# A change to a kernel

A Trainium2 kernel in raw Bass. Each change is traced through the code before it is run; then its result is given, and at the end why.

## The inputs

From the reference program:

~~~python
D_MODEL = 1024
BATCH = 1
SEQ = 256
DEPTH = 2
DEC_BATCH = 8
DEC_SEQ = 8
PAST_LEN = 1024
PAGE_SIZE = 128
N_EVEN = (DEPTH + 1) // 2
N_ODD = DEPTH // 2
H_A = 8
DK_A = 32
DV_A = 64
QK_A = H_A * 2 * DK_A
W_A = H_A * DV_A
A_COLS = 2 * QK_A + W_A
H_B = 8
N_B = 64
W_B = H_B * N_B
LORA_W = 64
LORA_A = 64
LORA_G = 128
B_COLS = 3 * W_B + LORA_W + LORA_A + LORA_G
IN_COLS_EVEN = A_COLS + B_COLS
MIX_EVEN = W_A + W_B
CHUNK = 128
G_C = 8
E_C = 2 * D_MODEL
CG = E_C // G_C
D_FF = 2816
N_EXPERTS = 8
TOP_K = 2
D_FF_E = 1408
Q_BLOCK = 128
RMS_EPS = 1e-6
LN_EPS = 1e-5
LNX_EPS = 64e-5
NEG_INF = -1e30
kernel_name = 'hybrid_diffattn_rwkv7_gmlp_moe_step'
~~~

The reference program's inputs, by name, type and shape:

~~~text
x_prompt: float32 [1, 256, 1024]
x_sample: float32 [8, 8, 1024]
cache_k: float32 [1, 80, 128, 8, 64]
cache_v: float32 [1, 80, 128, 8, 64]
state_wkv: float32 [1, 8, 8, 64, 64]
state_shift: float32 [1, 8, 1792]
page_table: int32 [8, 8]
c_prompt: float32 [1, 1024]
c_sample: float32 [8, 1024]
w_mod: float32 [2, 1024, 6144]
b_mod: float32 [2, 6144]
norm1_g: float32 [2, 1024]
norm2_g: float32 [2, 1024]
final_g: float32 [1024]
w_in_e: float32 [1, 1024, 3328]
w_out_e: float32 [1, 1024, 1024]
lam_q1: float32 [1, 32]
lam_k1: float32 [1, 32]
lam_q2: float32 [1, 32]
lam_k2: float32 [1, 32]
subln_g: float32 [1, 64]
mu_b: float32 [1, 1792]
w0: float32 [1, 512]
w_up: float32 [1, 64, 512]
a0: float32 [1, 512]
a_up: float32 [1, 64, 512]
g_up: float32 [1, 128, 512]
k_k: float32 [1, 512]
k_a: float32 [1, 512]
r_k: float32 [1, 8, 64]
lnx_g: float32 [1, 512]
lnx_b: float32 [1, 512]
w_in_o: float32 [1, 1024, 4096]
lnv_g: float32 [1, 2048]
lnv_b: float32 [1, 2048]
w_s: float32 [1, 8, 128, 128]
b_s: float32 [1, 8, 128]
w_out_o: float32 [1, 2048, 1024]
ffn_gate: float32 [1, 1024, 2816]
ffn_up: float32 [1, 1024, 2816]
ffn_down: float32 [1, 2816, 1024]
router_w: float32 [1, 1024, 8]
router_b: float32 [1, 8]
exp_gate: float32 [1, 8, 1024, 1408]
exp_up: float32 [1, 8, 1024, 1408]
exp_down: float32 [1, 8, 1408, 1024]
~~~

## The kernel

This version passes the check below. Parts that the changes do not touch are left out, as marked.

~~~python
import math
from contextlib import ExitStack
import concourse.bass as bass
import numpy as np
from concourse import mybir
F32 = mybir.dt.float32
F32R = mybir.dt.float32r
I32 = mybir.dt.int32
ALU = mybir.AluOpType
ACT = mybir.ActivationFunctionType
AX = mybir.AxisListType
ds = bass.ds
P = 128
D = 1024
KT = D // P
TP, NB, DS = 256, 8, 8
# ... lines 17 to 24 left out
EC, GC, CHUNK = 2048, 8, 128
DFF, DFE, NE = 2816, 1408, 8
FT, FE = DFF // P, DFE // P
RING = 4
SLOT = 22 * P
CAP = 128
# ... lines 31 to 39 left out
N_IN_O, N_OUT_O, N_EXP = 16, 8, FE + 4
# ... lines 41 to 47 left out
G_OUT_O = G_IN_O + N_IN_O
G_EXP = G_OUT_O + N_OUT_O
DONE0 = RING
READ0 = 2
S_IN_E = 0
S_GU = S_IN_E + N_IN_E
# ... lines 54 to 59 stand in the diff
    def at(self, name, turn=0):
        return turn * len(self.names) + (self.base + self.names.index(name) + 1)
def by_four(eng, n, body):
    full = n // RING
    if full > 1:
        with eng.Fori(0, full) as i:
            for k in range(RING):
                body(i * RING + k, k, i)
    elif full:
        for k in range(RING):
            body(k, k, 0)
    for k in range(n % RING):
        body(full * RING + k, k, full)
# ... lines 73 to 121 left out
def program(nc, ctx, a, o):
    def sb(name, shape, dt=F32):
        return ctx.enter_context(nc.sbuf_tensor(name, shape, dt))
    def sem(name):
        return ctx.enter_context(nc.semaphore(name))
    ring = sb("ring", [P, RING, SLOT])
# ... lines 128 to 135 left out
    cst, at = {}, 0
# ... lines 137 to 154 left out
    def split_tensor(name, at, *shape):
        assert at + int(np.prod(shape)) <= n_arena
        with ExitStack() as place:
            if at:
                place.enter_context(nc.sbuf_tensor(f"below_{name}", [P, at], F32))
            return place.enter_context(nc.sbuf_tensor(name, [P, *shape], F32R))
    hid_hi, hid_lo = (split_tensor(n, x * FT * T, FT, T) for x, n in enumerate(("hid_hi", "hid_lo")))
# ... lines 162 to 170 left out
    um_hi, um_lo = (split_tensor(n, at_um + x * (EC // P) * T, EC // P, T)
                    for x, n in enumerate(("um_hi", "um_lo")))
    ps = ctx.enter_context(nc.psum_tensor("ps", [P, 8, 512], F32))
    class Area:
        def __init__(self, at=0):
            self.at = at
        def take(self, *shape):
            n = int(np.prod(shape))
            v = arena[:, self.at:self.at + n]
            self.at += n
            assert self.at <= n_arena, (self.at, n_arena)
            if len(shape) == 2:
                v = v.rearrange("p (a b) -> p a b", b=shape[1])
            elif len(shape) == 3:
                v = v.rearrange("p (a b c) -> p a b c", b=shape[1], c=shape[2])
            return v
    ident, block64 = cst["ident"], cst["block64"]
# ... lines 188 to 190 left out
    landed = [sem(f"weights_landed{s}") for s in range(RING)]
    chunk_done, chunk_read = sem("chunk_done"), sem("chunk_read")
# ... lines 193 to 198 left out
    def wait_weights(eng, g0, k, i):
        eng.wait_ge(landed[slot(g0, k)], 16 * (use(g0, k, i) + 1))
    def wait_psum(eng, g0, c):
        eng.wait_ge(chunk_read, c + (g0 + 1))
    def wait_done(eng, g0, c):
        eng.wait_ge(chunk_done, c + (g0 + 1 + DONE0))
# ... lines 205 to 208 left out
    hi_ready, lo_ready = sem("weights_hi"), sem("weights_lo")
    def parts(s0, k, kt, n, stride=SLOT):
        at = ((s0 + k) % 2) * stride
        return [wsplit[:, x + at:x + at + kt * n].rearrange("p (k n) -> p k n", n=n)
                for x in (0, 2 * stride)]
    def split_hi(eng, copy, g0, s0, c, k, i, kt, n, stride=SLOT):
        wait_weights(eng, g0, k, i)
        eng.wait_ge(chunk_done, c + (g0 - 1 + DONE0))
        copy(parts(s0, k, kt, n, stride)[0], slot_view(g0, k, kt, n)).then_inc(hi_ready, 1)
    def split_lo(eng, g0, s0, c, k, i, kt, n, stride=SLOT):
        eng.wait_ge(hi_ready, c + (s0 + 1))
        hi, lo = parts(s0, k, kt, n, stride)
        eng.tensor_tensor(lo, slot_view(g0, k, kt, n), hi.bitcast(F32), ALU.subtract
                          ).then_inc(lo_ready, 1)
    def split_both(dve, g0, s0, n_chunks, kt, n, stride=SLOT):
        def body(c, k, i):
            split_hi(dve, nc.vector.tensor_copy, g0, s0, c, k, i, kt, n, stride)
            split_lo(dve, g0, s0, c, k, i, kt, n, stride)
        by_four(dve, n_chunks, body)
    def act_copy(out, in_):
        return nc.scalar.activation(out, in_, ACT.Copy)
    def split_hi_all(act, g0, s0, n_chunks, kt, n, stride=SLOT):
        by_four(act, n_chunks, lambda c, k, i: split_hi(act, act_copy, g0, s0, c, k, i, kt, n, stride))
    def split_lo_all(pool, g0, s0, n_chunks, kt, n, stride=SLOT):
        by_four(pool, n_chunks, lambda c, k, i: split_lo(pool, g0, s0, c, k, i, kt, n, stride))
    def three_passes(out, w, x, first, last):
        for p, (u, v) in enumerate(((w[0], x[0]), (w[0], x[1]), (w[1], x[0]))):
            mm = nc.tensor.matmul(out, u, v, start=first and p == 0, stop=last and p == 2)
        return mm
    silu_ready, modrow_ready, mod_turned, mod_ready = (
        sem("silu_ready"), sem("modrow_ready"), sem("mod_turned"), sem("mod_ready"))
    def mod_tensor(pe, g0, u, unit):
        pe.wait_ge(silu_ready, 1)
        pe.wait_ge(mod_ready, unit + 1)
        for k in range(4):
            wait_weights(pe, g0, k, u)
            if k == 0:
                pe.wait_ge(chunk_read, RING * u + (g0 + READ0))
# ... lines 247 to 252 left out
            mm.then_inc(chunk_done, 1)
# ... lines 254 to 257 left out
    def mod_scalar(act, g0, u, unit):
        act.wait_ge(chunk_done, RING * u + (g0 + RING + DONE0))
        act.wait_ge(mod_ready, unit + 1)
        nc.scalar.activation(modrow[:, :], ps[:, 5, 0:2 * P], ACT.Copy).then_inc(chunk_read, 4)
# ... lines 262 to 287 left out
        for kt in range(KT):
# ... lines 289 to 291 left out
    def norm_vector(dve, n, layer, sc, sh, mod_count):
# ... lines 293 to 311 left out
        else:
# ... lines 313 to 320 left out
            last = nc.vector.tensor_tensor(
                hs, hs, modT[:, layer, sh:sh + KT, 1:NC_].unsqueeze(3).to_broadcast(full), ALU.add)
        if n < 3:
# ... lines 324 to 326 left out
            last = nc.vector.tensor_tensor(hx_lo[:, :, :], hT[:, :, :], hx_hi[:, :, :].bitcast(F32),
# ... lines 328 to 344 left out
    def columns_tensor(pe, g0, n, kt, tiles, rhs, first_wait):
        first_wait(pe)
        def body(c, k, i):
            wait_weights(pe, g0, k, i)
            wait_psum(pe, g0, c)
            w = slot_view(g0, k, kt, tiles * P)
            for t in range(tiles):
                for q in range(kt):
                    mm = nc.tensor.matmul(ps[:, pbank(g0, k) + t, 0:T], w[:, q, t * P:t * P + P],
                                          rhs[:, q, :], start=q == 0, stop=q == kt - 1)
            mm.then_inc(chunk_done, 1)
        by_four(pe, n, body)
    def columns_split(pe, g0, s0, n, kt, tiles, x, first_wait, stride=SLOT):
        first_wait(pe)
        def body(c, k, i):
            pe.wait_ge(lo_ready, c + (s0 + 1))
            wait_psum(pe, g0, c)
            w = parts(s0, k, kt, tiles * P, stride)
            for t in range(tiles):
                for q in range(kt):
                    mm = three_passes(ps[:, pbank(g0, k) + t, 0:T],
                                      [v[:, q, t * P:t * P + P] for v in w],
                                      [v[:, q, :] for v in x], q == 0, q == kt - 1)
            mm.then_inc(chunk_done, 1)
        by_four(pe, n, body)
    def residual_vector(dve, g0, n, tiles, layer, gate):
        def body(c, k, i):
            dve.drain()
            wait_done(dve, g0, c)
            for t in range(tiles):
                if t:
                    dve.drain()
                residual_tile(dve, ps[:, pbank(g0, k) + t:pbank(g0, k) + t + 1, :], layer, gate,
                              c * tiles + t, chunk_read if t == tiles - 1 else None)
# ... lines 379 to 386 left out
    def in_e_scalar(act):
        def body(c, k, i):
            wait_done(act, G_IN_E, c)
            nc.scalar.activation(projT[:, ds(2 * c, 2), :],
                                 ps[:, pbank(G_IN_E, k):pbank(G_IN_E, k) + 2, 0:T],
                                 ACT.Copy).then_inc(chunk_read, 1)
# ... lines 393 to 400 left out
    for _ in range(2):
# ... lines 402 to 428 left out
    pa_pe = Steps(sem("pattn_pe"), ["prT0", "prT1", "o0", "o1"], 4)
    pa_dve = Steps(sem("pattn_dve"), ["pr0", "pr1", "values"])
    pa_max, pa_exp = sem("pattn_max"), sem("pattn_exp")
    pa_act = Steps(sem("pattn_act"), ["prTs0", "prTs1", "os0", "os1"], 4)
# ... lines 433 to 455 left out
    def vtok_scalar(act):
        act.wait_ge(vtok_pe, 1)
        nc.scalar.activation(Vtok[:, :, :], ps[:, 0:2, :], ACT.Copy).then_inc(vtok_act, 1)
# ... lines 459 to 504 left out
    def pattn_vector(dve, j, more):
# ... lines 506 to 508 left out
        for b in range(2):
# ... lines 510 to 519 left out
            for h2 in range(2):
                last = nc.vector.scalar_tensor_tensor(
# ... lines 522 to 525 left out
        nc.vector.tensor_copy(Vst[:, :, :], Vtok[:, :, ds(j * P, P)]).then_inc(pa_dve.sem, 1)
# ... lines 527 to 536 left out
    def pattn_scalar(act, j, more):
        for b in range(2):
            act.wait_ge(pa_pe.sem, pa_pe.at(f"prT{b}", j))
            nc.scalar.activation(prPT[b][:, :, :].rearrange("p a k -> p (a k)"),
                                 ps[:, 4 + 3 * b, :], ACT.Copy).then_inc(pa_act.sem, 1)
        for b in range(2):
            act.wait_ge(pa_pe.sem, pa_pe.at(f"o{b}", j))
            nc.scalar.activation(mixT[:, ds(j, 1), b * P:b * P + P],
                                 ps[:, 4 + 3 * b:5 + 3 * b, 0:P], ACT.Copy).then_inc(pa_act.sem, 1)
# ... lines 546 to 550 left out
    sa_dve = [Steps(sem(f"sattn_dve{i}"), ["smax", "cm", "om"]) for i in range(2)]
    sa_pe = [Steps(sem(f"sattn_pe{i}"), ["S", "PT", "O", "F"], 4) for i in range(2)]
    sa_act = [Steps(sem(f"sattn_act{i}"), ["vn", "exp", "pT", "ms"], 4) for i in range(2)]
    def sattn_pages(eng, par, i):
        for g in range(NPG):
            page = eng.value_load(ptab[0:1, ds(i * (2 * NPG) + (par * NPG + g), 1)],
                                  min_val=0, max_val=N_POOL - 1)
            if g == 0:
                eng.wait_ge(sa_pe[par].sem, sa_pe[par].at("S", i) - 4)
# ... lines 560 to 562 left out
        for g in range(NPG):
            page = eng.value_load(ptab[0:1, ds(i * (2 * NPG) + (par * NPG + g), 1)],
                                  min_val=0, max_val=N_POOL - 1)
            if g == 0:
                eng.wait_ge(sa_pe[par].sem, sa_pe[par].at("O", i) - 4)
            eng.dma_start(Vp[par][:, g, :], a["cache_v"][ds(page, 1)].rearrange("o p n -> p (o n)")
                          ).then_inc(v_landed[par], 16)
    def sattn_first_load(sp):
        sp.wait_ge(consts_in, 16 * N_CONST_LOADS)
        sp.wait_ge(shift_done, 1)
        sattn_pages(sp, 0, 0)
    def sattn_load(sp):
        sp.wait_ge(pa_pe.sem, pa_pe.at("o1", 3))
# ... lines 576 to 581 left out
        dve.wait_ge(sa_pe[par].sem, sa_pe[par].at("S", i) - 4)
# ... lines 583 to 588 left out
        dve.wait_ge(sa_pe[par].sem, sa_pe[par].at("S", i))
# ... lines 590 to 663 left out
        act.wait_ge(sa_pe[par].sem, sa_pe[par].at("S", i))
# ... lines 665 to 670 left out
    def sattn_scalar(act, i, more):
        for par in range(2):
# ... lines 673 to 677 left out
            nc.scalar.activation(prTs[par][:, :, :].rearrange("p g n -> p (g n)"),
                                 ps[:, 2 * par, :], ACT.Copy).then_inc(sa_act[par].sem, 1)
# ... lines 680 to 682 left out
            nc.scalar.activation(
                mixT[:, 0:4, ds(i * (2 * DS) + (TP + par * DS), DS)],
                ps[:, 2 * par + 1, 64:64 + 4 * DS].rearrange("p (j s) -> p j s", s=DS),
                ACT.Copy).then_inc(sa_act[par].sem, 1)
    sub = {n: sem(f"subnorm_{n}") for n in ("sq", "sum", "var", "root", "scale", "cast", "done")}
# ... lines 688 to 740 left out
    kv_stored, ones_ready = sem("outputs_stored"), sem("ones_ready")
# ... lines 742 to 748 left out
    def shift_vector(dve):
# ... lines 750 to 756 left out
        for m in range(14):
            last = nc.vector.scalar_tensor_tensor(pb[:, m, :], diff[:, m, :], mu[:, m:m + 1],
# ... lines 759 to 764 left out
    def rwkv_loads(pool):
        pool.wait_ge(sa_pe[0].sem, sa_pe[0].at("O", NB // 2 - 1))
        pool.wait_ge(kv_stored, 32)
        for dst, src in ((waup, a["wa_up"]), (gup, a["g_up"]), (scan_keep, a["scan_keep"]),
                         (S9[:, 1:9, :], a["s_init"])):
            pool.dma_start(dst, src).then_inc(rwkv_in, 16)
# ... lines 771 to 774 left out
    def rwkv_prep_scalar(act):
# ... lines 776 to 778 left out
        act.wait_ge(kv_stored, 32)
# ... lines 780 to 816 left out
    def rwkv_prep_vector(dve):
# ... lines 818 to 853 left out
        nc.vector.tensor_tensor(mixT[:, 0:4, :], mixT[:, 0:4, :], ps[:, 0:4, 0:T], ALU.mult
                                ).then_inc(sub["done"], 1)
# ... lines 856 to 887 left out
    def rtile_vector(dve, part, i):
# ... lines 889 to 918 left out
        for s, src in (("s3", 2), ("s4", 3), ("s5", 1))[:3 - part]:
# ... lines 920 to 939 left out
        def chunk_matrices(cc):
# ... lines 941 to 944 left out
            for q in (0, 64):
                last = nc.vector.tensor_tensor(
# ... lines 947 to 983 left out
        for dst, src, s in ((ex1, cum, -KAPPA), (ex2, cum, KAPPA), (ex3, cumprev, -KAPPA)):
# ... lines 985 to 1017 left out
    def rtile_tensor(pe, part, i):
# ... lines 1019 to 1021 left out
        pe.wait_ge(sub["done"], 1)
        for b, src in ((0, stQ), (1, stK), (2, stB), (3, stV)):
# ... lines 1024 to 1131 left out
        pe.wait_ge(r_dve, D_.at("rw", i))
# ... lines 1133 to 1140 left out
    def rwkv_post_scalar(act):
# ... lines 1142 to 1144 left out
        nc.scalar.activation(gg[:, :, :], ps[:, 0:4, 0:T], ACT.Copy).then_inc(po["g_read"], 1)
# ... lines 1146 to 1227 left out
    def gu_tensor(pe):
        pe.wait_ge(h_ready, 2)
        def body(c, k, i):
            pe.wait_ge(lo_ready, c + (S_GU + 1))
            wait_psum(pe, G_GU, c)
            w = parts(S_GU, k, 2 * KT, P)
            for t in range(2):
                for q in range(KT):
                    mm = three_passes(ps[:, pbank(G_GU, k) + t, 0:T],
                                      [v[:, t * KT + q, :] for v in w],
                                      [hx_hi[:, q, :], hx_lo[:, q, :]], q == 0, q == KT - 1)
            mm.then_inc(chunk_done, 1)
        by_four(pe, N_GU, body)
    def gu_split_first(act):
        act.wait_ge(mix_ready, 1)
        act.wait_ge(kv_stored, 16 * 3)
        split_hi(act, act_copy, G_GU, S_GU, 0, 0, 0, 2 * KT, P)
    def gu_scalar(act):
        def body(c, k, i):
            if not (isinstance(c, int) and c == N_GU - 1):
                c1, k1 = c + 1, k + 1
                split_hi(act, act_copy, G_GU, S_GU, c1, k1, i, 2 * KT, P)
            wait_done(act, G_GU, c)
            act.wait_ge(hid_ready, c + 1)
            nc.scalar.activation(sgate[k % 2], ps[:, pbank(G_GU, k), 0:T], ACT.Silu
                                 ).then_inc(hid_act, 1)
        by_four(act, N_GU, body)
    def gu_vector(dve):
        dve.drain().then_inc(hid_ready, 2)
        def body(c, k, i):
            h = htmp[:, k % 2:k % 2 + 1, :]
            hi = hid_hi[:, ds(c, 1), :]
            dve.wait_ge(hid_act, c + 1)
            nc.vector.tensor_tensor(h, sgate[k % 2].unsqueeze(1),
                                    ps[:, pbank(G_GU, k) + 1:pbank(G_GU, k) + 2, 0:T], ALU.mult
                                    ).then_inc(chunk_read, 1)
            dve.drain()
            nc.vector.tensor_copy(hi, h)
            dve.drain()
            nc.vector.tensor_tensor(hid_lo[:, ds(c, 1), :], h, hi.bitcast(F32), ALU.subtract)
            dve.drain().then_inc(hid_ready, 1)
        by_four(dve, N_GU, body)
    aO = Area(0)
    uT = aO.take(EC // P, T)
# ... lines 1272 to 1290 left out
    def odd_loads(pool):
        pool.wait_ge(x_ready, 3)
        for dst, src in ((lnvg, a["lnv_g"].partition_broadcast(P)),
# ... lines 1294 to 1298 left out
            pool.dma_start(dst, src).then_inc(odd_in, 16)
    def in_o_tensor(pe):
        columns_split(pe, G_IN_O, S_IN_O, 8, KT, 2, (hx_hi, hx_lo), lambda e: e.wait_ge(h_ready, 3),
                      KT * 256)
        def body(c, k, i):
            g0, s0 = G_IN_O + 8, S_IN_O + 8
            pe.wait_ge(lo_ready, c + (s0 + 1))
            wait_psum(pe, g0, c)
            w = parts(s0, k, KT, 2 * P, KT * 256)
            for n in range(3):
                rows = P if n < 2 else TS
                for q in range(KT):
                    mm = three_passes(
                        ps[0:rows, pbank(g0, k) + n // 2, (n % 2) * 256:(n % 2) * 256 + 256],
                        [v[:, q, n * P:n * P + rows] for v in (hx_hi, hx_lo)],
                        [v[:, q, :] for v in w], q == 0, q == KT - 1)
            mm.then_inc(chunk_done, 1)
        by_four(pe, 8, body)
    def in_o_scalar(act):
        def body_u(c, k, i):
            wait_done(act, G_IN_O, c)
            b = pbank(G_IN_O, k)
            nc.scalar.activation(uT[:, ds(2 * c, 2), :], ps[:, b:b + 2, 0:T], ACT.Gelu
                                 ).then_inc(chunk_read, 1)
        by_four(act, 8, body_u)
        act.drain().then_inc(u_ready, 1)
        def body_v(c, k, i):
# ... lines 1326 to 1330 left out
            nc.scalar.activation(vtk[0:TS, 2, ds(c * 256, 256)], ps[0:TS, b + 1, 0:256], ACT.Gelu
                                 ).then_inc(chunk_read, 1)
# ... lines 1333 to 1344 left out
    def v_norm_vector(dve):
# ... lines 1346 to 1352 left out
        def statistics(c):
            dve.wait_ge(chunk_read, G_IN_O + 8 + c + 1 + READ0)
# ... lines 1355 to 1378 left out
        for rows, n in parts_:
            last = nc.vector.scalar_tensor_tensor(aggr[rows, n, 2:3], aggr[rows, n, 0:1], -1.0,
                                                  aggr[rows, n, 1:2], ALU.mult, ALU.mult)
        last.then_inc(lnv_scale, 1)
        for half in range(2):
# ... lines 1384 to 1388 left out
            for n in range(2):
                last = nc.vector.tensor_tensor(vtk[:, n, cols], vtk[:, n, cols], lnvb[:, cols],
# ... lines 1391 to 1400 left out
    def mixed_tensor(pe):
        pe.wait_ge(odd_masked, 1)
        for m in range(EC // P):
            g = m // 2
            if m % (EC // P // 2) == 0:
                pe.wait_ge(v_ready, 1 + m // (EC // P // 2))
                pe.wait_ge(v_ready_sample, 1 + m // (EC // P // 2))
# ... lines 1408 to 1414 left out
    def mixed_vector(dve):
        dve.wait_ge(u_ready, 1)
        for m in range(EC // P):
            dve.wait_ge(mixed_mm, m + 1)
            nc.vector.tensor_tensor(mtmp[:, m % 2, :], ps[:, 4 + m % 4, 0:T], bsB[:, m // 2, :],
                                    ALU.add).then_inc(mixed_rd, 1)
# ... lines 1421 to 1449 stand in the diff
    cmpA = aE.take(3, 64)
    cmpB = aE.take(3, 64)
    beaten = aE.take(3, NE)
    sel = aE.take(3, NE + 1)
    gate = aE.take(3, NE + 1)
    rank = aE.take(3, NE + 1)
    tot = aE.take(NE)
    r1 = aE.take(3)
    r2 = aE.take(3)
    rounds_f = aE.take(2)
    router_in = sem("router_loads")
    rt_pe = Steps(sem("router_pe"), ["logits", "lgtok", "h2a", "h2b", "h2c", "rank"])
    rt_act = Steps(sem("router_act"), ["lgT", "h2a", "h2b", "h2c", "exp"])
    rt_dve = Steps(sem("router_dve"), ["max", "gate", "rounds"])
# ... lines 1464 to 1472 stand in the diff
        pool.dma_start(rbB, a["router_b"].partition_broadcast(P)).then_inc(router_in, 16)
    def router_tensor(pe):
        pe.wait_ge(router_in, 32)
        pe.wait_ge(h_ready, 4)
        for q in range(KT):
            mm = nc.tensor.matmul(ps[0:NE, 0, 0:T], rw[:, q, :], hT[:, q, :], start=q == 0,
# ... lines 1479 to 1481 left out
        for n in range(3):
            rows = P if n < 2 else TS
            mm = nc.tensor.transpose(ps[0:rows, 1, n * NE:n * NE + NE], lgT[0:NE, n * P:n * P + rows],
                                     ident[0:NE, 0:NE])
# ... lines 1486 to 1502 left out
    def router_scalar(act):
        act.wait_ge(rt_pe.sem, rt_pe.at("logits"))
        nc.scalar.activation(lgT[0:NE, :], ps[0:NE, 0, 0:T], ACT.Copy).then_inc(rt_act.sem, 1)
# ... lines 1506 to 1513 left out
    def router_vector(dve):
# ... lines 1515 to 1526 left out
        nc.vector.tensor_tensor(ex[:, :, :], lg[:, :, :], r1.unsqueeze(2).to_broadcast([P, 3, NE]),
                                ALU.subtract).then_inc(rt_dve.sem, 1)
# ... lines 1529 to 1571 left out
    def rounds(eng):
        eng.wait_ge(rt_dve.sem, rt_dve.at("rounds"))
        return eng.value_load(rounds_i[0:1, 0:1], min_val=1, max_val=3)
    def each_expert(eng, body, after_round=None):
        n = rounds(eng)
        with eng.Fori(0, n) as r:
            with eng.Fori(0, NE) as e:
                body(e, r * NE + e)
            if after_round is not None:
                after_round()
    S_BASE = [len([g for g in range(G_EXP) if g % RING == s]) for s in range(RING)]
    def expert_slot(j):
        return (G_EXP + j) % RING
    def expert_use(j, turn):
        s = expert_slot(j)
# ... lines 1587 to 1592 stand in the diff
                rows = P if n < 2 else TS
                mm = nc.tensor.matmul(ps[:, 4 + q // 4, (q % 4) * CAP:(q % 4) * CAP + CAP],
                                      h2tok[0:rows, n, q * P:q * P + P], Psel[0:rows, n, :],
                                      start=n == 0, stop=n == 2)
        mm.then_inc(ex_pe.sem, 1)
    def scatter_tensor(pe, hf, done):
        for q in range(4):
            m = 4 * hf + q
# ... lines 1601 to 1623 stand in the diff
                    scatter_tensor(pe, 1, ex_pe.sem)
                if j == 2:
                    pe.wait_ge(ex_dve.sem, ex_dve.at("accB", t))
                    for n in range(3):
                        rows = P if n < 2 else TS
                        mm = nc.tensor.transpose(ps[:, 6, n * P:n * P + rows], Pgat[0:rows, n, :],
                                                 ident[0:rows, 0:rows])
# ... lines 1631 to 1645 stand in the diff
        pe.wait_ge(last_ye, 1)
        scatter_tensor(pe, 0, last_pe)
        pe.wait_ge(last_acc, 1)
        scatter_tensor(pe, 1, last_pe)
# ... lines 1650 to 1673 stand in the diff
            act.drain().then_inc(ex_act.sem, 1)
        each_expert(act, body)
        act.drain().then_inc(last_ye, 1)
    def select_vector(dve, e):
        for n in range(3):
            nc.vector.tensor_scalar(Psel[:, n, :], cst["iota"], rank[:, n, ds(e, 1)],
                                    sel[:, n, ds(e, 1)], ALU.is_equal, ALU.mult)
        dve.drain()
        for n in range(3):
            last = nc.vector.tensor_scalar(Pgat[:, n, :], Psel[:, n, :], gate[:, n, ds(e, 1)],
# ... lines 1684 to 1688 left out
    def expert_vector(dve):
        nc.vector.memset(ye, 0.0)
        nc.vector.memset(PgT, 0.0)
# ... lines 1692 to 1709 stand in the diff
            dve.drain()
        each_expert(dve, body, after_round)
        dve.wait_ge(last_pe, 1)
        accumulate_vector(0).then_inc(last_acc, 1)
        dve.wait_ge(last_pe, 2)
        accumulate_vector(1)
        dve.drain()
        for m in range(KT):
# ... lines 1718 to 1720 left out
    def load_weights(sp):
        def phase(g0, n, w, c0=0):
            size = w.shape[2]
            def body(c, k, i):
                sp.wait_ge(chunk_done, c + (g0 + 1))
                sp.dma_start(ring[:, slot(g0, k), 0:size],
                             w[ds(c + c0, 1)].rearrange("o p n -> p (o n)")
                             ).then_inc(landed[slot(g0, k)], 16)
            by_four(sp, n, body)
# ... lines 1730 to 1732 left out
        sattn_first_load(sp)
        phase(G_MOD1 + N_MOD_ATTN - 4, 4, a["w_mod"], N_MOD_A + N_MOD_ATTN - 4)
        sattn_load(sp)
        phase(G_MOD1 + N_MOD_ATTN, N_MOD_B - N_MOD_ATTN, a["w_mod"], N_MOD_A + N_MOD_ATTN)
        phase(G_OUT_E, N_OUT_E, a["w_out_e"])
        phase(G_GU, N_GU, a["ffn_gu"])
# ... lines 1739 to 1760 stand in the diff
        (attc, a["attc"]), (lamw[:, :, :].rearrange("p a k -> p (a k)"), a["lamv"].partition_broadcast(P)),
        (ptab[:, :], a["page_table"])]
    N_CONST_LOADS = len(CONST_LOADS) + 1
    block = ctx.enter_context(nc.Block())
    @block.sync
    def _(sp):
        sp.dma_start(cT[:, :, :], a["c_t"]).then_inc(inputs_in, 16)
        sp.dma_start(consts[:, :], a["consts"]).then_inc(inputs_in, 16)
        sp.dma_start(xT[:, :, :], a["x_t"]).then_inc(inputs_in, 16)
        load_weights(sp)
        sp.wait_ge(h_ready, 5)
        sp.dma_start(o["y"], hT[:, :, :]).then_inc(stores, 16)
        sp.wait_ge(stores, 16)
    @block.gpsimd
    def _(pool):
        for dst, src in CONST_LOADS:
            pool.dma_start(dst, src).then_inc(consts_in, 16)
        pool.dma_start(shift_in[:, :, :], a["shift"]).then_inc(consts_in, 16)
        pool.wait_ge(proj_ready, 1)
        pool.dma_start(o["k"], projT[:, 4:8, :]).then_inc(kv_stored, 16)
        pool.dma_start(o["v"], projT[:, 8:12, :]).then_inc(kv_stored, 16)
# ... lines 1782 to 1786 left out
        pool.dma_start(o["wkv"], S9[:, :, :]).then_inc(kv_stored, 16)
        pool.wait_ge(kv_stored, 16 * 3)
        pool.wait_ge(mix_ready, 1)
        split_lo_all(pool, G_GU, S_GU, N_GU, 2 * KT, P)
        split_lo_all(pool, G_DN, S_DN, N_DN, FT, P)
        odd_loads(pool)
        v_norm_sample(pool)
# ... lines 1794 to 1804 stand in the diff
        nc.scalar.activation(cT[:, :, :], cT[:, :, :], ACT.Silu).then_inc(silu_ready, 1)
        norm0 = norm_scalar
        with act.Fori(0, 2) as u:
# ... lines 1808 to 1832 left out
        norm_scalar(act, 2)
        in_o_scalar(act)
        split_hi_all(act, G_OUT_O, S_OUT_O, 2, *out_o_kn)
# ... lines 1836 to 1841 stand in the diff
    @block.vector
    def _(dve):
        nc.vector.memset(ones[:, :], 1.0).then_inc(ones_ready, 1)
        dve.drain().then_inc(mod_ready, 1)
        dve.drain().then_inc(chunk_read, READ0)
# ... lines 1847 to 1876 left out
        residual_vector(dve, G_DN, N_DN, 1, 0, G2)
        norm_vector(dve, 2, 1, SC1, SH1, 12)
        v_norm_vector(dve)
# ... lines 1880 to 1885 stand in the diff
    @block.tensor
    def _(pe):
        pe.drain().then_inc(chunk_done, DONE0)
# ... lines 1889 to 1914 left out
        columns_split(pe, G_DN, S_DN, N_DN, FT, 1, (hid_hi, hid_lo),
                      lambda e: e.wait_ge(hid_ready, N_GU + 2))
        norm_tensor(pe, 2)
# ... lines 1918 to 1924 stand in the diff
        norm_tensor(pe, 4)
def kernel(**inputs):
# ... lines 1927 to 1929 left out
    def tiles(w, cols):
        k, m = w.shape
        return w.reshape(k // P, P, m // cols, cols).transpose(2, 1, 0, 3).reshape(m // cols, P, -1)
    def columns(v):
        return v.reshape(-1, P).T
    x = np.concatenate([n["x_prompt"].reshape(TP, D), n["x_sample"].reshape(TS, D)])
    c = np.concatenate([n["c_prompt"], n["c_sample"], np.zeros((32 - NC_, D), np.float32)])
    k, v = n["cache_k"][0], n["cache_v"][0]
# ... lines 1938 to 1944 stand in the diff
        "consts": np.concatenate(list(const_columns().values()), 1),
        "attc": attention_constants(),
        "scan_keep": scan_mask(),
        "gains": np.stack([columns(g) for g in (n["norm1_g"][0], n["norm2_g"][0], n["norm1_g"][1],
                                                n["norm2_g"][1], n["final_g"])], 1),
        "b_mod": n["b_mod"].reshape(2, 48, P).transpose(2, 0, 1),
        "colsE": np.concatenate(
            [columns(n["mu_b"][0])] + [columns(n[q].reshape(-1)) for q in
             ("w0", "a0", "k_k", "k_a", "r_k", "lnx_g", "lnx_b")]
            + [np.tile(n["subln_g"][0], 2)[:, None]] + [np.zeros((P, 31), np.float32)], 1),
        "lamv": np.stack([n[q][0] for q in ("lam_q1", "lam_k1", "lam_q2", "lam_k2")]).reshape(-1),
        "page_table": n["page_table"].reshape(1, -1),
        "shift": n["state_shift"][0].reshape(NB, 14, P).transpose(2, 1, 0),
# ... lines 1958 to 1960 left out
        "wa_up": np.concatenate([n["w_up"][0], n["a_up"][0]]),
        "g_up": n["g_up"][0],
        "w_mod": n["w_mod"].reshape(2, 4, 2, P, 6, D).transpose(0, 4, 1, 3, 2, 5).reshape(48, P, -1),
        "w_in_e": tiles(n["w_in_e"][0], 256),
        "w_out_e": tiles(n["w_out_e"][0], 256),
        "ffn_gu": gu.reshape(FT, P, -1),
        "ffn_down": tiles(n["ffn_down"][0], P),
        "w_in_o": tiles(wo, 256),
        "lnv_g": n["lnv_g"][0], "lnv_b": n["lnv_b"][0],
        "b_s": np.concatenate([n["b_s"][0], n["b_s"][0], np.tile(n["b_s"][0][:, :DS], (1, NB))], 1).reshape(-1),
        "w_s": ws,
        "w_s8": np.tile(ws[:DS, :, :DS], (NB, 1, NB)),
# ... lines 1973 to 1979 stand in the diff
                "wkv": [P, NC_, 256], "cv": [TS, EC]}
    nc = _bacc.Bacc("TRN2", target_bir_lowering=False, num_devices=1)
# ... lines 1982 to 2001 left out
~~~

## The check

Each version is built for the chip and then run in the instruction-level simulator with its race detector on. The run must end, and the outputs must be finite and agree with the reference within bounds. A version can fail by a data race, a semaphore race, a deadlock, NaN or inf, wrong values, a read of memory that it has not written, or a refusal by the build. The simulator fills memory that was never written with NaN and refuses most reads of bytes that still belong to an earlier tile.

## Change 1, to the kernel above

~~~diff
--- before.py
+++ after.py
@@ -54,6 +54,7 @@
 S_DN = S_GU + N_GU
 S_IN_O = S_DN + N_DN
 S_OUT_O = S_IN_O + N_IN_O
+S_EXP = S_OUT_O + N_OUT_O
 class Steps:
     def __init__(self, sem, names, base=0):
         self.sem, self.names, self.base = sem, names, base
@@ -1421,29 +1422,39 @@
             dve.drain()
             nc.vector.tensor_tensor(uT[:, m, :], uT[:, m, :], mtmp[:, m % 2, :], ALU.mult
                                     ).then_inc(gated, 1)
+        mixed_lo(dve, range(LO_POOL, EC // P), gated_lo_v)
     def mixed_scalar(act):
         act.wait_ge(v_ready_sample, 2)
         for m in range(EC // P):
             act.wait_ge(gated, m + 1)
             nc.scalar.activation(um_hi[:, m, :], uT[:, m, :], ACT.Copy).then_inc(gated_hi, 1)
-    def mixed_pool(pool):
-        for m in range(EC // P):
-            pool.wait_ge(gated_hi, m + 1)
-            pool.tensor_tensor(um_lo[:, m, :], uT[:, m, :], um_hi[:, m, :].bitcast(F32),
-                               ALU.subtract).then_inc(gated_lo, 1)
-    gated, gated_hi, gated_lo = sem("gated"), sem("gated_hi"), sem("gated_lo")
-    aE = Area(0)
+    def mixed_lo(eng, tiles, done):
+        for m in tiles:
+            eng.wait_ge(gated_hi, m + 1)
+            eng.tensor_tensor(um_lo[:, m, :], uT[:, m, :], um_hi[:, m, :].bitcast(F32),
+                              ALU.subtract).then_inc(done, 1)
+    gated, gated_hi = sem("gated"), sem("gated_hi")
+    gated_lo, gated_lo_v = sem("gated_lo_pool"), sem("gated_lo_vector")
+    LO_POOL = 9
+    ESLOTS = 3
+    wexp = split_tensor("wexp", 0, 2 * ESLOTS * SLOT)
+    at_xg = 2 * ESLOTS * SLOT
+    xg_hi, xg_lo = (split_tensor(n, at_xg + x * KT * CAP, KT, CAP)
+                    for x, n in enumerate(("xg_hi", "xg_lo")))
+    at_he = at_xg + 2 * KT * CAP
+    he_hi, he_lo = (split_tensor(n, at_he + x * FE * CAP, FE, CAP)
+                    for x, n in enumerate(("he_hi", "he_lo")))
+    aE = Area(at_he + 2 * FE * CAP)
+    rw = aE.take(KT, NE)
+    rbB = aE.take(NE)
     h2tok = aE.take(3, D)
     acc = aE.take(KT, T)
-    xg = aE.take(KT, CAP)
-    hidE = aE.take(FE, CAP)
-    sgE = [aE.take(CAP) for _ in range(2)]
+    sgE = [aE.take(P) for _ in range(2)]
+    htok = [aE.take(P) for _ in range(2)]
     ye = aE.take(D)
     PgT = aE.take(T)
     Psel = aE.take(3, CAP)
     Pgat = aE.take(3, CAP)
-    rw = aE.take(KT, NE)
-    rbB = aE.take(NE)
     lgT = aE.take(T)
     lg = aE.take(3, NE)
     ex = aE.take(3, NE)
@@ -1464,9 +1475,16 @@
     EX0 = 1
     ex_pe = Steps(sem("expert_pe"), ["scatterA", "scatterB", "turned", "gather"], EX0)
     ex_dve = Steps(sem("expert_dve"), ["accA", "accB", "select"], EX0)
-    ex_act = Steps(sem("expert_act"), ["PgT", "xg", "ye"], EX0)
-    silu_e, hid_e = sem("expert_silu"), sem("expert_hidden")
-    moe_over = sem("experts_over")
+    ex_act = Steps(sem("expert_act"), ["PgT", "xg", "ye"], EX0 + 1)
+    silu_e, mult_e, turn_e = sem("expert_silu"), sem("expert_product"), sem("expert_hidden_turned")
+    hid_hi_e, hid_e = sem("expert_hidden_hi"), sem("expert_hidden")
+    xg_lo_e = sem("expert_gathered_lo")
+    lo_v, lo_g = sem("expert_weights_lo_vector"), sem("expert_weights_lo_gpsimd")
+    def expert_pool(pool):
+        def body(e, t):
+            for j in BY_POOL:
+                expert_lo(pool, j, t, lo_g)
+        each_expert(pool, body)
     def router_loads(pool):
         pool.wait_ge(x_ready, 4)
         pool.dma_start(rw[:, :, :], a["router_w"]).then_inc(router_in, 16)
@@ -1587,6 +1605,31 @@
         per = len([q for q in range(N_EXP) if expert_slot(q) == s])
         before = len([q for q in range(j) if expert_slot(q) == s])
         return turn * per + (S_BASE[s] + before + 1)
+    BY_POOL = (2, 6, 10) + tuple(range(FE, N_EXP))
+    BY_DVE = tuple(j for j in range(N_EXP) if j not in BY_POOL)
+    def chunk_shape(j):
+        return (KT, 2 * P) if j < FE else (FE, 256)
+    def expert_parts(j):
+        kt, n = chunk_shape(j)
+        at = (j % ESLOTS) * SLOT
+        return [wexp[:, x + at:x + at + kt * n].rearrange("p (k n) -> p k n", n=n)
+                for x in (0, ESLOTS * SLOT)]
+    def expert_raw(j):
+        kt, n = chunk_shape(j)
+        return ring[:, expert_slot(j), 0:kt * n].rearrange("p (k n) -> p k n", n=n)
+    def expert_hi(act, j, t):
+        act.wait_ge(landed[expert_slot(j)], 16 * expert_use(j, t))
+        act.wait_ge(chunk_done, N_EXP * t + (G_EXP + j + 1 - ESLOTS + DONE0))
+        act_copy(expert_parts(j)[0], expert_raw(j)).then_inc(hi_ready, 1)
+    def expert_lo(eng, j, t, done):
+        eng.wait_ge(hi_ready, N_EXP * t + (S_EXP + j + 1))
+        hi, lo = expert_parts(j)
+        eng.tensor_tensor(lo, expert_raw(j), hi.bitcast(F32), ALU.subtract).then_inc(done, 1)
+    def wait_parts(pe, j, t):
+        if j in BY_POOL:
+            pe.wait_ge(lo_g, t * len(BY_POOL) + (BY_POOL.index(j) + 1))
+        else:
+            pe.wait_ge(lo_v, t * len(BY_DVE) + (BY_DVE.index(j) + 1))
     def gather_tensor(pe):
         for q in range(KT):
             for n in range(3):
@@ -1601,23 +1644,28 @@
             mm = nc.tensor.matmul(ps[:, 4 + q, 0:T], ye[:, m * P:m * P + P], PgT, start=True,
                                   stop=True)
         mm.then_inc(done, 1)
+    def turn_hidden(pe, j, t):
+        pe.wait_ge(mult_e, FE * t + (j + 1))
+        pe.wait_ge(hid_e, FE * t + (j + 1))
+        nc.tensor.transpose(ps[:, 2 + j % 2, 0:P], htok[j % 2], ident).then_inc(turn_e, 1)
     def expert_tensor(pe):
         pe.wait_ge(ex_dve.sem, EX0)
         gather_tensor(pe)
         def body(e, t):
             pe.wait_ge(ex_act.sem, 3 * t + EX0)
+            pe.wait_ge(xg_lo_e, t + 1)
             for j in range(FE):
-                g = G_EXP + j
-                pe.wait_ge(landed[expert_slot(j)], 16 * expert_use(j, t))
-                pe.wait_ge(chunk_read, N_EXP * t + (g + 1))
-                w = ring[:, expert_slot(j), 0:2 * KT * P].rearrange("p (k n) -> p k n", n=P)
-                for gu in range(2):
-                    for q in range(KT):
-                        mm = nc.tensor.matmul(ps[:, j % 2, gu * CAP:gu * CAP + CAP],
-                                              w[:, gu * KT + q, :], xg[:, q, :], start=q == 0,
-                                              stop=q == KT - 1)
+                wait_parts(pe, j, t)
+                pe.wait_ge(chunk_read, N_EXP * t + (G_EXP + j + 1))
+                w = expert_parts(j)
+                for q in range(KT):
+                    mm = three_passes(ps[:, j % 2, 0:2 * P], (xg_hi[:, q, :], xg_lo[:, q, :]),
+                                      [v[:, q, :] for v in w], q == 0, q == KT - 1)
                 mm.then_inc(chunk_done, 1)
+                if j:
+                    turn_hidden(pe, j - 1, t)
                 if j == 0:
+                    pe.wait_ge(ex_act.sem, 3 * t + (EX0 + 1))
                     scatter_tensor(pe, 0, ex_pe.sem)
                 if j == 1:
                     pe.wait_ge(ex_dve.sem, ex_dve.at("accA", t))
@@ -1631,15 +1679,15 @@
                     mm.then_inc(ex_pe.sem, 1)
             pe.wait_ge(ex_dve.sem, ex_dve.at("select", t))
             gather_tensor(pe)
+            turn_hidden(pe, FE - 1, t)
             pe.wait_ge(hid_e, FE * t + (FE + 2))
             for j in range(4):
-                g = G_EXP + FE + j
-                pe.wait_ge(landed[expert_slot(FE + j)], 16 * expert_use(FE + j, t))
-                pe.wait_ge(chunk_read, N_EXP * t + (g + 1))
-                w = ring[:, expert_slot(FE + j), 0:FE * 256].rearrange("p (k n) -> p k n", n=256)
+                wait_parts(pe, FE + j, t)
+                pe.wait_ge(chunk_read, N_EXP * t + (G_EXP + FE + j + 1))
+                w = expert_parts(FE + j)
                 for q in range(FE):
-                    mm = nc.tensor.matmul(ps[:, 2 + j % 2, 0:256], hidE[:, q, :], w[:, q, :],
-                                          start=q == 0, stop=q == FE - 1)
+                    mm = three_passes(ps[:, 2 + j % 2, 0:256], (he_hi[:, q, :], he_lo[:, q, :]),
+                                      [v[:, q, :] for v in w], q == 0, q == FE - 1)
                 mm.then_inc(chunk_done, 1)
         each_expert(pe, body)
         pe.wait_ge(ye_zero, 1)
@@ -1650,24 +1698,41 @@
     ye_zero, last_ye, last_acc, last_pe = (sem("ye_zero"), sem("last_ye"), sem("last_acc"),
                                            sem("last_scatter"))
     def gathered_scalar(act):
-        nc.scalar.activation(xg[:, :, :].rearrange("p (a k) c -> p a (k c)", a=2), ps[:, 4:6, :],
-                             ACT.Copy).then_inc(ex_act.sem, 1)
+        act_copy(xg_hi[:, :, :].rearrange("p (a k) c -> p a (k c)", a=2), ps[:, 4:6, :]
+                 ).then_inc(ex_act.sem, 1)
+    def gathered_vector(dve, t):
+        dve.wait_ge(ex_act.sem, 3 * t + EX0)
+        hi, lo = (v[:, :, :].rearrange("p (a k) c -> p a (k c)", a=2) for v in (xg_hi, xg_lo))
+        nc.vector.tensor_tensor(lo, ps[:, 4:6, :], hi.bitcast(F32), ALU.subtract
+                                ).then_inc(xg_lo_e, 1)
     def expert_scalar(act):
         act.wait_ge(ex_pe.sem, EX0)
         act.wait_ge(ye_zero, 1)
         gathered_scalar(act)
+        act.drain().then_inc(ex_act.sem, 1)
+        def hidden_hi(j, t):
+            act.wait_ge(turn_e, FE * t + (j + 1))
+            act_copy(he_hi[:, j, :], ps[:, 2 + j % 2, 0:CAP]).then_inc(hid_hi_e, 1)
         def body(e, t):
             for j in range(FE):
+                expert_hi(act, j + 2, t)
                 act.wait_ge(chunk_done, N_EXP * t + (G_EXP + j + 1 + DONE0))
-                act.wait_ge(hid_e, FE * t + (j + 1))
-                nc.scalar.activation(sgE[j % 2], ps[:, j % 2, 0:CAP], ACT.Silu
-                                     ).then_inc(silu_e, 1)
+                act.wait_ge(mult_e, FE * t + (j - 1)) if j > 1 else None
+                nc.scalar.activation(sgE[j % 2], ps[:, j % 2, 0:P], ACT.Silu).then_inc(silu_e, 1)
+                if j:
+                    hidden_hi(j - 1, t)
                 if j == 3:
                     act.wait_ge(ex_pe.sem, ex_pe.at("turned", t))
                     nc.scalar.activation(PgT, ps[:, 6, 0:T], ACT.Copy).then_inc(ex_act.sem, 1)
+            expert_hi(act, FE + 2, t)
             act.wait_ge(ex_pe.sem, ex_pe.at("gather", t))
             gathered_scalar(act)
+            hidden_hi(FE - 1, t)
             for j in range(4):
+                if j == 0:
+                    expert_hi(act, FE + 3, t)
+                elif j < 3:
+                    expert_hi(act, j - 1, t + 1)
                 act.wait_ge(chunk_done, N_EXP * t + (G_EXP + FE + j + 1 + DONE0))
                 nc.scalar.activation(ye[:, j * 256:j * 256 + 256], ps[:, 2 + j % 2, 0:256],
                                      ACT.Copy).then_inc(chunk_read, 1)
@@ -1692,18 +1757,31 @@
         dve.drain().then_inc(ye_zero, 1)
         select_vector(dve, 0)
         dve.drain().then_inc(hid_e, 2)
+        gathered_vector(dve, 0)
+        def hidden_lo(j, t):
+            dve.wait_ge(hid_hi_e, FE * t + (j + 1))
+            nc.vector.tensor_tensor(he_lo[:, j, :], ps[:, 2 + j % 2, 0:CAP],
+                                    he_hi[:, j, :].bitcast(F32), ALU.subtract).then_inc(hid_e, 1)
         def body(e, t):
             for j in range(FE):
+                if j + 2 in BY_DVE:
+                    expert_lo(nc.vector, j + 2, t, lo_v)
                 dve.wait_ge(silu_e, FE * t + (j + 1))
-                nc.vector.tensor_tensor(hidE[:, j, :], sgE[j % 2], ps[:, j % 2, CAP:2 * CAP],
+                nc.vector.tensor_tensor(htok[j % 2], sgE[j % 2], ps[:, j % 2, P:2 * P],
                                         ALU.mult).then_inc(chunk_read, 1)
-                dve.drain().then_inc(hid_e, 1)
+                dve.drain().then_inc(mult_e, 1)
+                if j:
+                    hidden_lo(j - 1, t)
                 if j < 2:
                     dve.wait_ge(ex_pe.sem, ex_pe.at("scatterA" if j == 0 else "scatterB", t))
                     accumulate_vector(j).then_inc(ex_dve.sem, 1)
                 if j == 3:
                     dve.wait_ge(ex_pe.sem, ex_pe.at("turned", t))
                     select_vector(dve, e + 1)
+            hidden_lo(FE - 1, t)
+            gathered_vector(dve, t + 1)
+            for j in range(2):
+                expert_lo(nc.vector, j, t + 1, lo_v)
         def after_round():
             dve.drain()
             nc.vector.tensor_scalar(rank[:, :, :], rank[:, :, :], -float(CAP), None, ALU.add)
@@ -1739,22 +1817,28 @@
         phase(G_DN, N_DN, a["ffn_down"])
         phase(G_IN_O, N_IN_O, a["w_in_o"])
         phase(G_OUT_O, N_OUT_O, a["w_out_o"])
+        def load(j, e, t):
+            s = expert_slot(j)
+            back = [q for q in range(j) if expert_slot(q) == s]
+            if back:
+                need = back[-1] + 1
+            else:
+                need = max([q for q in range(N_EXP) if expert_slot(q) == s][-1] + 1 - N_EXP,
+                           j - RING + 1)
+            sp.wait_ge(chunk_done, N_EXP * t + (G_EXP + DONE0 + need))
+            if j < FE:
+                src, size = a["exp_gu"][ds(e * FE + j, 1)], 2 * KT * P
+            else:
+                src, size = a["exp_down"][ds(e * 4 + (j - FE), 1)], FE * 256
+            sp.dma_start(ring[:, s, 0:size], src.rearrange("o p n -> p (o n)")
+                         ).then_inc(landed[s], 16)
         def body(e, t):
-            for j in range(N_EXP):
-                s = expert_slot(j)
-                back = [q for q in range(j) if expert_slot(q) == s]
-                if back:
-                    need = back[-1] + 1
-                else:
-                    need = max([q for q in range(N_EXP) if expert_slot(q) == s][-1] + 1 - N_EXP,
-                               j - RING + 1)
-                sp.wait_ge(chunk_done, N_EXP * t + (G_EXP + DONE0 + need))
-                if j < FE:
-                    src, size = a["exp_gu"][ds(e * FE + j, 1)], 2 * KT * P
-                else:
-                    src, size = a["exp_down"][ds(e * 4 + (j - FE), 1)], FE * 256
-                sp.dma_start(ring[:, s, 0:size], src.rearrange("o p n -> p (o n)")
-                             ).then_inc(landed[s], 16)
+            for j in range(2, N_EXP):
+                load(j, e, t)
+            for j in range(2):
+                load(j, e + 1, t + 1)
+        for j in range(2):
+            load(j, 0, 0)
         each_expert(sp, body)
     CONST_LOADS = [
         (gains[:, :, :], a["gains"]), (bmod[:, :, :], a["b_mod"]), (colsE[:, :], a["colsE"]),
@@ -1794,11 +1878,12 @@
         pool.wait_ge(v_ready_sample, 2)
         pool.dma_start(o["cv"], vtk[0:TS, 2, :]).then_inc(kv_stored, 16)
         split_lo_all(pool, G_OUT_O, S_OUT_O, 2, *out_o_kn)
-        mixed_pool(pool)
+        mixed_lo(pool, range(LO_POOL), gated_lo)
         split_lo_all(pool, G_OUT_O + 2, S_OUT_O + 2, N_OUT_O - 2, *out_o_kn)
         pool.wait_ge(kv_stored, 16 * 4)
         pool.wait_ge(shift_stored, 16)
         router_loads(pool)
+        expert_pool(pool)
     @block.scalar
     def _(act):
         act.wait_ge(inputs_in, 48)
@@ -1836,6 +1921,9 @@
         mixed_scalar(act)
         split_hi_all(act, G_OUT_O + 2, S_OUT_O + 2, N_OUT_O - 2, *out_o_kn)
         norm_scalar(act, 3)
+        act.wait_ge(kv_stored, 16 * 4)
+        for j in range(2):
+            expert_hi(act, j, 0)
         router_scalar(act)
         expert_scalar(act)
         norm_scalar(act, 4)
@@ -1880,6 +1968,9 @@
         mixed_vector(dve)
         residual_vector(dve, G_OUT_O, N_OUT_O, 1, 1, G1)
         norm_vector(dve, 3, 1, SC2, SH2, 12)
+        dve.wait_ge(kv_stored, 16 * 4)
+        for j in range(2):
+            expert_lo(nc.vector, j, 0, lo_v)
         router_vector(dve)
         expert_vector(dve)
         norm_vector(dve, 4, None, 0, 0, 12)
@@ -1918,7 +2009,8 @@
         in_o_tensor(pe)
         mixed_tensor(pe)
         columns_split(pe, G_OUT_O, S_OUT_O, N_OUT_O, EC // P, 1, (um_hi, um_lo),
-                      lambda e: e.wait_ge(gated_lo, EC // P), KT * 256)
+                      lambda e: (e.wait_ge(gated_lo, LO_POOL),
+                                 e.wait_ge(gated_lo_v, EC // P - LO_POOL)), KT * 256)
         norm_tensor(pe, 3)
         router_tensor(pe)
         expert_tensor(pe)
@@ -1938,7 +2030,8 @@
     wo = n["w_in_o"][0]
     ws = n["w_s"][0].transpose(2, 0, 1)
     gu = np.stack([tiles(n["ffn_gate"][0], P), tiles(n["ffn_up"][0], P)], 2)
-    eg = np.stack([np.stack([tiles(n[w][0][e], P) for e in range(NE)]) for w in ("exp_gate", "exp_up")], 3)
+    eg = np.stack([np.stack([tiles(n[w][0][e], P).reshape(FE, P, KT, P) for e in range(NE)])
+                   for w in ("exp_gate", "exp_up")], 4)
     given = {
         "x_t": x.reshape(T, KT, P).transpose(2, 1, 0),
         "c_t": c.reshape(32, KT, P).transpose(2, 1, 0),
@@ -1973,7 +2066,7 @@
         "w_out_o": tiles(n["w_out_o"][0], P),
         "router_w": n["router_w"][0].reshape(KT, P, NE).transpose(1, 0, 2),
         "router_b": n["router_b"][0],
-        "exp_gu": eg.reshape(NE * FE, P, -1),
+        "exp_gu": np.concatenate([eg.reshape(NE * FE, P, -1), eg[0, 0:2].reshape(2, P, -1)]),
         "exp_down": np.concatenate([tiles(n["exp_down"][0][e], 256) for e in range(NE)]),
     }
     returned = {"y": [P, KT, T], "k": [P, 4, T], "v": [P, 4, T], "shift": [P, 14, NC_],
~~~

### Trace

1. Hunks in order:
 - S_EXP is added, a base for `hi_ready`.
 - `um_lo` is split: GpSimd takes tiles 0..8 on `gated_lo`, Vector takes 9..15 on `gated_lo_v`.
 - The arena gains `wexp`, `xg_hi/lo`, `he_hi/lo`, `htok`; `xg` and `hidE` go; `rw`, `rbB` move.
 - `ex_act` base becomes EX0+1. New semaphores: `mult_e`, `turn_e`, `hid_hi_e`, `xg_lo_e`, `lo_v`, `lo_g`. `expert_pool` is added.
 - Helpers: `expert_hi`, `expert_lo`, `wait_parts`, `turn_hidden`.
 - `expert_tensor`, `expert_scalar`, `expert_vector` are rewritten to three passes; activations become stationary and the hidden tile is transposed in banks 2 and 3.
 - Loads are rotated by two chunks; `exp_gu` gains two padding rows and the gate/up columns are interleaved.

2. Dimensions: FE=11, N_EXP=15, SLOT=2816, KT*256=2048, FE*256=2816. ESLOTS=3, and 15%3=0, so `j % ESLOTS` continues across turns. The gate/up tile is reshaped to (FE,P,KT,P) and stacked on axis 4 after the expert axis: (NE,FE,P,KT,2,P). With np.stack over arrays of shape (NE,FE,P,KT,P), axis 4 gives exactly that. Per row it reads k, then 256 columns, gate first. `eg[0,0:2]` has shape (2,P,KT,2,P), so the concatenation fits. Row 88+j is legal for `load(j, e+1, t+1)` at e=7. The declared input shape is presumably taken from the array; that code is left out.

3. Arena placement in fp32 words: `wexp` 6*2816=16896; `xg` 2*1024=2048; `he` 2*1408=2816; so `aE` starts at 21760. T=TP+64=320. `aE` continues: rw 64, rbB 8, h2tok 3072, acc 2560, sgE 256, htok 256, ye 1024, PgT 320, Psel 384, Pgat 384, lgT 320 and small items, about 9,400, ending near 31,200 words or 122 KiB. `hid_hi/lo` alone need 2*22*320=14080. `n_arena` is left out, and `take` asserts it. The fit cannot be formed.

4. Does early `wexp` writing overwrite live odd-layer data? `aO` starts at 0 with uT of 16*320=5120 words. `expert_hi(0)` comes after `norm_scalar(act,3)`, and waits `chunk_done >= G_EXP+1-3+4 = G_EXP+2`. With DONE0=4, G_EXP+4 means all earlier chunks are done, so G_EXP+2 means two output chunks may be outstanding. But norm 3 requires the complete residual, whose last input is the last G_OUT_O chunk, ordering uT and um readers before it. `vtk` store `cv` is ordered by `kv_stored >= 64` on both Scalar and Vector. That closes the old SBUF reads on those engines. GpSimd's `expert_pool` writes only after `hi_ready` for j=2, downstream of the same point.

5. Router loads write `rw`, `rbB` at 21760 after `x_ready >= 4`, the odd residual. GpSimd also has waited the stores. The move is closed. `h2tok` and `acc` come later in the router.

6. `hi_ready` counting: out_o ends at S_EXP, and the expert increments are all on Scalar in chunk order. Order in the body: j+2 for j=0..10 gives 2..12, then FE+2=13, then 14, then j=1→0, j=2→1 of t+1. Order is 2..14,0,1, matching `N_EXP*t+S_EXP+j+1`. The prologue supplies 0 and 1.

7. `expert_hi(j)` overwrites part slot j%3, last used by chunk j-3; it waits chunk_done G_EXP+15t+j-2+4, meaning chunks through j-3 done. This also covers the lo write by either low engine, because PE waited lo for chunk j-3. Raw ring reuse: `load(j)` waits chunk back[-1] done, which follows lo of that chunk, which follows hi. For j with no back, s=expert_slot(j): slots have 3 or 4 chunks per turn; need = last-in-slot+1-15, or j-3. For j=0 with last q=12: need max(-2,-3)=-2, i.e. chunk 12 of t-1 done. At j=3, last q=11: max(-3,0)=0, safe. `landed` thresholds by use: sequence per slot remains in chunk order.

8. Deadlock test at the load: load(0,t+1) waits chunk 12 done; load(1) waits last q=13, need -1, chunk 13 done. `expert_hi(0,t+1)` is emitted in Scalar j=1 iteration, before Scalar waits chunk FE+1=12 done and evacuates bank 3. It needs landed chunk 0, which needs chunk 12 done. Chunk 12 on PE waits `chunk_read >= 15t+G_EXP+13`: with READ0=2 that means reads through chunk 10 have happened, independent of this evacuation. So PE can finish 12. `expert_hi(1,t+1)` in j=2 needs load(1), chunk 13 done; PE chunk 13 needs chunk_read through 11, performed by Scalar at j=0. It proceeds.

9. Scalar at j=0: `expert_hi(FE+3=14)` waits chunk 11 done; PE chunk 11 needs lo of 11 from GpSimd and `hid_e >= 11t+13`. hid_e comes from Vector `hidden_lo(10)` after Scalar `hidden_hi(10)`, emitted earlier. `expert_hi(13)` after j loop waits chunk 10 done, fine. Within j: `expert_hi(j+2)` waits chunk j-1 done; PE chunk j-1 needs chunk_read through chunk j-3, Vector's product. Vector before product j-3 runs `expert_lo(j-1)`, needing hi j-1, earlier on Scalar. Fine. Raw load j+2 waits chunk j-2, at j=0 chunk 14 of t-1. Fine.

10. Vector: lo order must match BY_DVE: BY_POOL is 2,6,10,11..14; BY_DVE is 0,1,3,4,5,7,8,9 (8 chunks). Prologue 0,1; body j+2 in 3,4,5,7,8,9; then 0,1 of t+1. Counts match. Pool has 7 per turn, in order. `expert_lo` of 0(t+1) on Vector waits hi, which needs chunk 12 done; Vector has nothing owing to chunk 12. Vector's `gathered_vector(t+1)` precedes it.

11. Turned tile: `turn_hidden(j-1)` waits `mult_e >= FE*t+j` and `hid_e >= FE*t+j`; hid_e starts at 2, so it means lo through j-3 done: bank 2+j%2 free. For j-1=0 at t+1, hid_e 11t+11+1 is already met, but banks 2 and 3 were then read by Scalar's ye evacuation. PE chunk 1 of t+1 waits chunk_read for 14 evacuations... chunk j waits reads through j-2: chunk 0 covers 13, chunk 1 covers 14, and turn 0 follows chunk 1. Bank 2 holds chunk 11 and 13, bank 3 holds 12 and 14. Closed.
 The down projection: chunk 11 writes bank 2 + 0, last hidden tile 10 used bank 2, and hid_e full closes it.

12. `htok[j%2]` rewritten by product j needs turn j-2 read. Vector did `hidden_lo(j-2)` in iteration j-1, after hid_hi and hence turn j-2. `sgE[j%2]` reuse waits `mult_e >= FE*t+j-1`, product j-2; for j=0,1 the last product of the previous turn is behind hid_hi of tile 10. The Vector writing `mult_e` through a drain covers htok.

13. Banks 4 and 5: `gathered_vector` reads them after `ex_act >= 3t+EX0`. The base is EX0=1; where does 1 come from? `gathered_scalar` first gives 1, drain gives 2; per body PgT, xg, ye add 3. After t turns: 3t+2. At turn t+1, gathered_vector waits 3(t+1)+1=3t+4: initial 2 plus PgT(3t+3), xg (3t+4). Correct. PE at body start waits 3t+1: gather t. `xg_lo_e >= t+1` precedes any scatter into banks 4..7. Then scatter waits 3t+2, ye. Correct. The accB/transposes into bank 6 keep ex_dve waits. `ex_act.at("PgT", t)` with base 2 is 3t+3, consistent.

14. Does the next gather overwrite xg while PE reads? Scalar waits ex_pe gather t; PE's gather follows all gate/up matmuls in order, and matmuls complete in order. Vector's xg_lo write follows xg_hi. `select_vector(e + 1)` keeps its wait on `turned` unchanged, which follows the previous gather. Before gather_tensor writes 4 and 5, select wait implies accB was done.

15. Bank conflict for initial phases: router uses banks 0..; expert chunk 0 PE follows on the same queue, and chunk_read only orders older chunks. Router Vector/Scalar reads precede rank/select, which `gather` awaits. After each expert loop, `xg` t+1 at the end is written harmlessly; the scatter waits `ye_zero` and `last_ye`. After_round's `rank` subtraction occurs after `select_vector(e+1)`; that pattern's column e+1=8 exists as NE+1.

16. End of rounds: Scalar/Vector/loads process chunks 0,1 of a turn past the end; the same count on all engines, padded rows valid for DRAM; `load` inside a round boundary uses e+1=8, the padding copies expert 0, as next round needs. Correct values then.

17. Operand checks: GpSimd `expert_lo` reads SBUF only. `eng.tensor_tensor` with `nc.vector` passed is used with `wait_ge`, so `expert_lo(nc.vector, ...)` calls `eng.wait_ge` on `nc.vector`; Bass shows `nc.vector.wait_ge` as legal. `act.wait_ge(...) if j > 1 else None` is inert for j=0,1. F32R stationary and moving are both legal as in `three_passes`; the transpose of F32 htok with F32 ident matches. PSUM: 512 words, `0:2*P` fits.

18. Weighing: the riskiest access is Vector's lo read of banks 2 and 3 and htok reuse, closed by `hid_e`, `chunk_read` and `hid_hi_e`. The one unformed item is arena space; `take` guards it. `by_four` Vector `mixed_lo` waits Scalar's `gated_hi`, which waits `v_ready_sample` and `gated`, all incremented earlier. The forecast is a pass.

Verdict before the run: it passes the check (chance of passing: 71 in 100).

### Result

The version failed with a data race.

~~~text
PsumBankConflict: PSUM bank conflict (core 0): PE WRITE(ps) and the earlier DVE READ(ps) both use PSUM bank 4, partitions 0-31, and nothing orders them: the earlier instruction is DVE instruction #1278 and engine PE is only synchronized with DVE instructions through #1277.
Prior Instruction I-5455 : DVE TensorTensor wait:S[expert_act]>=R[DVE_tmp_5452] out=[dt.float32r@xg_lo_set:[[1024, 128], [1, 1024]]] in=[dt.float32@ps_set+2048:[[4096, 128], [1, 1024]], dt.float32@xg_hi_set:[[1024, 128], [1, 1024]]] op=AluOpType.subtract  update:S[expert_gathered_lo]++1
Current Instruction I-9651 :  PE Matmult wait:S[last_ye]>=1 out=[dt.float32@ps_set+2048:[[4096, 128], [1, 320]]] in=[dt.float32@arena_set+29000:[[32526, 128], [1, 320]], dt.float32@arena_set+27976:[[32526, 128], [1, 128]]] start_tensor_calc=True stop_tensor_calc=True tile_size=(128, 128) tile_position=(0, 0) 
~~~

## Trying a fix

The message pairs PE's matmul I-9651, `wait:S[last_ye]>=1`, which writes bank 4, with DVE instruction #1278, the subtract of `gathered_vector` that reads `ps[:, 4:6, :]`; PE knows DVE only through #1277. The change added that read and its count `xg_lo_e`. The body gathers for turn t+1, and only the next body waits `xg_lo_e >= t + 1`. After the last turn no body follows: `scatter_tensor(pe, 0, last_pe)` waits `ye_zero` and `last_ye`, and Scalar's drain covers `gathered_scalar` but not Vector's subtract. A repair must order that subtract before the final scatter. The number of turns is a run-time value, so a fixed `xg_lo_e` count will not do. A Vector drain after the loop can give `last_acc` its first increment; PE waits 1, then 2 before the second scatter. Banks 2 and 3 have no such open read.

~~~diff
--- before.py
+++ after.py
@@ -1693,6 +1693,7 @@
         pe.wait_ge(ye_zero, 1)
         pe.wait_ge(last_ye, 1)
+        pe.wait_ge(last_acc, 1)
         scatter_tensor(pe, 0, last_pe)
-        pe.wait_ge(last_acc, 1)
+        pe.wait_ge(last_acc, 2)
         scatter_tensor(pe, 1, last_pe)
     ye_zero, last_ye, last_acc, last_pe = (sem("ye_zero"), sem("last_ye"), sem("last_acc"),
@@ -1788,4 +1789,5 @@
             dve.drain()
         each_expert(dve, body, after_round)
+        dve.drain().then_inc(last_acc, 1)
         dve.wait_ge(last_pe, 1)
         accumulate_vector(0).then_inc(last_acc, 1)
~~~

Vector's drain completes the last subtract before `last_acc` reaches 1, and PE writes bank 4 only after that. The second increment follows `last_pe >= 1`, so it comes after PE's first wait, and PE asks for 2 before the second scatter. Vector's loop needs nothing from PE's tail, so no cycle arises. No space is added. The run already reached the tail; what remains is the last norm, whose lines are left out, and the values. Chance of passing: 88 in 100.

The patched version passed the check.

The run confirms that a Vector drain counted on `last_acc` orders the final read of banks 4 and 5 before PE's closing scatter, and no second fault showed; the patched version was not run on a chip. The patch cures the fault and keeps the whole change. Because the drain stands after the loop, it also holds the first closing scatter behind Vector's last two `expert_lo` calls and its last `rank` update, which the fault did not require.

## Why change 1 failed

Rule, from the Trainium skill's PSUM page: Vector and TensorE accesses to one PSUM bank and quadrant must be ordered, reads included. Before the change only Scalar's `gathered_scalar` read the gathered result in banks 4 and 5, so its drain into `last_ye` was enough for the closing scatter.

On a chip an overlap would raise PSUM_COLLISION. But the read follows `hidden_lo` at once, while PE first has four down chunks, 132 matmuls, and Scalar's evacuation. Overlap looks unlikely, though no line excludes it; not run.

The trace in hindsight. Steps 13 and 15 went wrong. Step 13 says "`xg_lo_e >= t+1` precedes any scatter into banks 4..7". That holds only for scatters inside the body; two `scatter_tensor` calls stand after `each_expert(pe, body)`. Step 15 reached that tail and closed it with "the scatter waits `ye_zero` and `last_ye`", looking at the written `xg` and not at the PSUM that is read. It took `last_ye` to cover every reader.

Counting `xg_lo_e` shows the gap: one increment before the loop and one per turn, so one more than PE's waits. Step 18 then named banks 2 and 3 as the riskiest read. It also put `mixed_lo` under `by_four`, though it is a plain loop, `for m in tiles:`; that slip did not bear on the failure. Nor did the one in step 11, "bank 2+j%2 free": `turn_hidden(j-1)` writes bank 2+(j-1)%2, and the read of tile j-3 that the wait covers frees that same bank.

To carry over. When a change gives a prefetched PSUM result a second reading engine inside a pipelined loop, follow the final prefetch past the loop and check that the next writer of those banks is ordered after the reads of each reading engine, not just the original one.
